# A change to a kernel

A Trainium2 kernel in raw Bass. Each change is traced through the code before it is run; then its result is given, and at the end why.

## The inputs

From the reference program:

~~~python
D_MODEL = 1024
BATCH = 1
SEQ = 512
DEPTH = 1
GRID_W = 64
NA_HEADS = 8
NA_HEAD_DIM = 64
NA_WIDTH = NA_HEADS * NA_HEAD_DIM
WIN_H_MAX = 8
WIN_W = 16
GLA_HEADS = 4
GLA_DK = 64
GLA_DV = 128
GLA_KEY_WIDTH = GLA_HEADS * GLA_DK
GLA_VAL_WIDTH = GLA_HEADS * GLA_DV
GLA_GATE_RANK = 16
GLA_GATE_NORMALIZER = 16.0
GLA_CHUNK = 64
MIX_WIDTH = NA_WIDTH + GLA_VAL_WIDTH
IN_SIZES = (NA_WIDTH, NA_WIDTH, NA_WIDTH, GLA_KEY_WIDTH, GLA_KEY_WIDTH, GLA_VAL_WIDTH, GLA_VAL_WIDTH, GLA_GATE_RANK, GLA_GATE_RANK)
IN_PROJ_WIDTH = sum(IN_SIZES)
N_GROUPS = 4
EXPERTS_PER_GROUP = 8
N_EXPERTS = N_GROUPS * EXPERTS_PER_GROUP
TOP_K_IN_GROUP = 2
D_FF_EXPERT = 512
RMS_EPS = 1e-6
kernel_name = 'hybrid_na_gla_hiermoe_encoder'
_drawn_inputs = setup_inputs
def setup_inputs(seed: int = 0) -> dict:
    key = jax.random.key(seed)
    ks = jax.random.split(key, 20)
    nrm = lambda k, shape, scale: jax.random.normal(k, shape, jnp.float32) * scale
    L = DEPTH
    return {
        'x': nrm(ks[0], (BATCH, SEQ, D_MODEL), 1.0),
        'norm_mix_g': 1.0 + nrm(ks[1], (L, D_MODEL), 0.01),
        'w_in': nrm(ks[2], (L, D_MODEL, IN_PROJ_WIDTH), D_MODEL ** -0.5),
        'w_g2_f': nrm(ks[3], (L, GLA_GATE_RANK, GLA_KEY_WIDTH), GLA_GATE_RANK ** -0.5),
        'b_g_f': nrm(ks[4], (L, GLA_KEY_WIDTH), 0.1),
        'w_g2_b': nrm(ks[5], (L, GLA_GATE_RANK, GLA_KEY_WIDTH), GLA_GATE_RANK ** -0.5),
        'b_g_b': nrm(ks[6], (L, GLA_KEY_WIDTH), 0.1),
        'gla_norm_g': 1.0 + nrm(ks[7], (L, GLA_DV), 0.01),
        'rpb': nrm(ks[8], (L, NA_HEADS, 2 * WIN_H_MAX - 1, 2 * WIN_W - 1), 0.02),
        'w_out': nrm(ks[9], (L, MIX_WIDTH, D_MODEL), MIX_WIDTH ** -0.5),
        'norm_ffn_g': 1.0 + nrm(ks[10], (L, D_MODEL), 0.01),
        'w_grp': nrm(ks[11], (L, D_MODEL, N_GROUPS), D_MODEL ** -0.5),
        'b_grp': nrm(ks[12], (L, N_GROUPS), 0.01),
        'w_exp': nrm(ks[13], (L, D_MODEL, N_EXPERTS), D_MODEL ** -0.5),
        'b_exp': nrm(ks[14], (L, N_EXPERTS), 0.01),
        'w_gate': nrm(ks[15], (L, N_EXPERTS, D_MODEL, D_FF_EXPERT), D_MODEL ** -0.5),
        'w_up': nrm(ks[16], (L, N_EXPERTS, D_MODEL, D_FF_EXPERT), D_MODEL ** -0.5),
        'w_down': nrm(ks[17], (L, N_EXPERTS, D_FF_EXPERT, D_MODEL), D_FF_EXPERT ** -0.5),
        'final_norm_g': 1.0 + nrm(ks[18], (D_MODEL,), 0.01),
    }
def setup_inputs(seed=0):
    import zlib
    import numpy as np
    out = dict(_drawn_inputs(seed))
    spreads = {}
    factors = {'norm_mix_g': 2.865,
     'b_g_f': 2.755,
     'gla_norm_g': 6.659,
     'rpb': 8.0,
     'norm_ffn_g': 3.817,
     'b_grp': 5.223,
     'b_exp': 5.499,
     'final_norm_g': 5.814}
    for name, (base, spread) in spreads.items():
        noise = np.random.default_rng([zlib.crc32(name.encode()), seed]).standard_normal(out[name].shape)
        drawn = base * np.exp(spread * noise) if base else spread * noise
        out[name] = __import__('jax').numpy.asarray(drawn.astype(out[name].dtype))
    for name, factor in factors.items():
        out[name] = (out[name] * factor).astype(out[name].dtype)
    return out
~~~

## The kernel

This version passes the check below. Parts that the changes do not touch are left out, as marked.

~~~python
from contextlib import ExitStack
import concourse.bass as bass
from concourse import mybir
ALU = mybir.AluOpType
ACT = mybir.ActivationFunctionType
AX = mybir.AxisListType
F32 = mybir.dt.float32
BF16 = mybir.dt.bfloat16
U32 = mybir.dt.uint32
I32 = mybir.dt.int32
P = 128
D = 1024
T = 512
TT = T // P
KC = D // P
GRID_W = 64
ROWS = T // GRID_W
WIN_W = 16
NA_HEADS, NA_DIM = 8, 64
PAIRS = NA_HEADS // 2
BLK_W = P // ROWS
BLOCKS = GRID_W // BLK_W
KEY_W = 2 * BLK_W
NKEY = KEY_W * ROWS
KEY_START = [min(max(b * BLK_W - WIN_W // 2, 0), GRID_W - KEY_W) for b in range(BLOCKS)]
BIAS_VAR = [0, 1, 1, 2]
RPB_H, RPB_W = 2 * ROWS - 1, 2 * WIN_W - 1
RPB_RUN = RPB_W * (ROWS - 1) + KEY_W + WIN_W
RPB_PAD = WIN_W
GLA_HEADS, DK, DV = 4, 64, 128
CHUNK = 64
NCH = T // CHUNK
HP = GLA_HEADS // 2
RANK = 16
GROUPS, PER_GROUP = 4, 8
EXPERTS = GROUPS * PER_GROUP
FF = 512
FC = FF // P
SLOTS = 64
RING = 3
UNITS = 10
SETS = 4
LAST = EXPERTS - 1
PIECES = 4
EPS = 1e-6
NEG = -1e30
LOWEST = -3e38
UNIT_BANKS = 2
GV_UNITS = range(5, 9)
GR_FIRST = range(9, 9 + UNIT_BANKS)
V_BANKS = [6, 7, 0, 1]
GLA_BANK = [0] * 6 + [2, 3]
POOL_TILES = 2
Y_BANK = [7, 1]
IN_NQ, IN_NK, IN_NV, IN_GQK, IN_GV, IN_GR, IN_LR = 0, 512, 1024, 1536, 2048, 2560, 3072
def unit_bank(n):
    return 2 + n - GV_UNITS[0] if n in GV_UNITS else n % UNIT_BANKS
def ff_chunk(k):
    return slice(256 * (k // 2) + k % 2, 256 * (k // 2) + 256, 2)
def words(kib):
    return int(kib * 256)
def mixer_and_moe(nc, x, rpb, w_in, w_g2, b_g, gla_g, g_mix, w_out, g_ffn, g_ffn_T, w_r, b_r, w_gate, w_up, w_down, g_fin,
                  c_small, c_mask, c_scan, c_tok, out, limit=SLOTS):
    with ExitStack() as ctx:
        arena = ctx.enter_context(nc.sbuf_tensor("arena", [P, words(219)], F32))
        pbank = [ctx.enter_context(nc.psum_tensor(f"bank{i}", [P, 512], F32)) for i in range(8)]
        upper_b = ctx.enter_context(nc.sbuf_tensor("upper_b", [P, P], BF16))
        ones_b = ctx.enter_context(nc.sbuf_tensor("ones_b", [P, P], BF16))
        both_b = ctx.enter_context(nc.sbuf_tensor("both_b", [P, TT, EXPERTS], BF16))
        y_tok = nc.dram_tensor("y_tok", [2 * T * 2, D // 2], F32).ap()
        def sem(name):
            return ctx.enter_context(nc.semaphore(name))
        def at(kib, *shape):
            n = 1
            for s in shape:
                n *= s
            v = arena[:, words(kib):words(kib) + n]
            if len(shape) == 2:
                return v.rearrange("p (a b) -> p a b", b=shape[1])
            if len(shape) == 3:
                return v.rearrange("p (a b c) -> p a b c", b=shape[1], c=shape[2])
            return v
        hT = at(0, KC, T)
        w_buf = [at(16, KC, 512), at(32, KC, 512)]
        bias = at(48, NA_HEADS, 3, NKEY)
        na_v = at(72, 2 * BLOCKS - 1, 512)
# ... lines 87 to 92 left out
        xs = at(102, TT, D)
        gb = at(102, 4, T)
        k_rows = at(102, 4, TT, P)
        q_rel = at(110, 4, T)
        rpb_run = at(118, NA_HEADS, RPB_RUN)
        k_rel = at(118, 4, T)
        o_junk = at(118, 16, DV)
        vT = at(110, PAIRS, T)
        k_dec = at(126, 4, T)
        o_rows = at(126, TT, 512)
        w_og = [at(102, KC // 4, D), at(179, KC // 4, D)]
        w_on = at(112, KC // 2, D)
        q_exp = at(134, 4, T)
        scan_keep = at(140, T)
# ... lines 107 to 130 left out
        def take(n):
            v = small[:, pos[0]:pos[0] + n]
            pos[0] += n
            return v
        ident, upper, causal, iota = take(128), take(128), take(64), take(SLOTS)
# ... lines 136 to 149 left out
        def rtake(*shape):
            n = 1
            for s in shape:
                n *= s
            v = rt[:, rpos[0]:rpos[0] + n]
            rpos[0] += n
            assert rpos[0] <= 768
            if len(shape) == 2:
                v = v.rearrange("p (a b) -> p a b", b=shape[1])
            return v
# ... lines 160 to 176 left out
        def gate_unit(e):
            return at(unit_kib[3 * e % UNITS], KC, FF)
        def up_unit(e):
            return at(unit_kib[(3 * e + 1) % UNITS], KC, FF)
        def wrapped(e):
            return 3 * e % UNITS == UNITS - 1
        def gate_and_up(e, k, cols):
            gate = gate_unit(e)[:, k, cols]
            step = words(unit_kib[(3 * e + 1) % UNITS] - unit_kib[3 * e % UNITS])
            return bass.AP(gate.tensor, gate.offset, [gate.ap[0], [step, 2], gate.ap[-1]])
        def down_unit(e):
            return at(unit_kib[(3 * e + 2) % UNITS], FC, D)
# ... lines 189 to 218 left out
        xT_done, hT_act, hT_vec = sem("xT_done"), sem("hT_act"), sem("hT_vec")
        unit_done, unit_evicted = sem("unit_done"), sem("unit_evicted")
        gates_done, z_done, abs_done, expa_done = sem("gates_done"), sem("z_done"), sem("abs_done"), sem("expa_done")
        softp_done, g_done, scan_done, d1_done = sem("softp_done"), sem("g_done"), sem("scan_done"), sem("d1_done")
        e12_done, q_rel_done, k_rel_done, d3_done = sem("e12_done"), sem("q_rel_done"), sem("k_rel_done"), sem("d3_done")
        e3_done, dec_done, e4_done = sem("e3_done"), sem("dec_done"), sem("e4_done")
        k_dec_done, q_exp_done = sem("k_dec_done"), sem("q_exp_done")
        r_step, rg_done, bias_done = sem("r_step"), sem("rg_done"), sem("bias_done")
        kT_done, k_rows_done, scores_done = sem("kT_done"), sem("k_rows_done"), sem("scores_done")
        st_zero, sb_copied, st_done = sem("st_zero"), sem("sb_copied"), sem("st_done")
        state_done, state_used = sem("state_done"), sem("state_used")
        o_done, oss_done, oms_done, oroot_done = sem("o_done"), sem("oss_done"), sem("oms_done"), sem("oroot_done")
        orstd_done, y_done, yg_done, yg_evicted = sem("orstd_done"), sem("y_done"), sem("yg_done"), sem("yg_evicted")
        v_done, v_act, v_vec = sem("v_done"), sem("v_act"), sem("v_vec")
        s_done, s_added, nmax_done = sem("s_done"), sem("s_added"), sem("nmax_done")
        exp_done, rsum_done, p_scaled = sem("exp_done"), sem("rsum_done"), sem("p_scaled")
        pT_done, pT_evicted, pv_done, yn_evicted = sem("pT_done"), sem("pT_evicted"), sem("pv_done"), sem("yn_evicted")
        wout_in, g2_in, gf_in = sem("wout_in"), sem("g2_in"), sem("gf_in")
        wo_done, x1_done = sem("wo_done"), sem("x1_done")
        xr_done, res_pool = sem("xr_done"), sem("res_pool")
# ... lines 239 to 268 left out
        def x1_by_chunk(t):
            return x1[:, t].rearrange("p (q k) -> p k q", k=KC)
# ... lines 271 to 273 left out
        groups = [("lr", None, IN_LR), ("gqk", 0, IN_GQK), ("gv", 1, IN_GV), ("gr", 0, IN_GR),
                  ("nq", 1, IN_NQ), ("nk", 0, IN_NK), ("nv", 1, IN_NV)]
        @block.sync
        def _(sp):
# ... lines 278 to 285 left out
            for g in (1, 2):
                sp.dma_start(w_buf[groups[g][1]], win_d[:, :, groups[g][2]:groups[g][2] + 512]).then_inc(win_in[g], 16)
            for h in range(NA_HEADS):
                run = bass.AP(rpb.tensor, h * RPB_H * RPB_W, [[1, BLK_W], [RPB_W, ROWS], [1, RPB_RUN]])
                sp.dma_start(rpb_run[:, h], run).then_inc(bias_in, 16)
            sp.dma_start(mask.rearrange("p a b -> p (a b)"), c_mask).then_inc(bias_in, 16)
            sp.dma_start(scan_keep, c_scan).then_inc(late_in, 16)
            sp.dma_start(gla_gb, gla_g.broadcast_to((P, DV))).then_inc(late_in, 16)
            sp.dma_start(b_r_sb, b_r.broadcast_to((P, GROUPS + EXPERTS))).then_inc(late_in, 16)
            sp.dma_start(tok_c, c_tok).then_inc(late_in, 16)
            for g in range(3, 7):
                sp.wait_ge(unit_done, 1 + 4 * (g - 2))
                sp.dma_start(w_buf[groups[g][1]], win_d[:, :, groups[g][2]:groups[g][2] + 512]).then_inc(win_in[g], 16)
            sp.wait_ge(state_done, NCH - 1)
            sp.dma_start(w_og[0], wout_d[:, KC // 2:3 * KC // 4]).then_inc(wog_in, 16)
# ... lines 301 to 306 left out
            def flat(w):
                return w.rearrange("p k f -> p (k f)")
            def load_g(e):
                sp.dma_start(flat(gate_unit(e)), flat(wg_d[e])).then_inc(wg_in[e % SETS], 16)
            def load_u(e):
                sp.dma_start(flat(up_unit(e)), flat(wu_d[e])).then_inc(wu_in[e % SETS], 16)
            def load_d(e):
                sp.dma_start(down_unit(e).rearrange("p (h c) d -> p h (c d)", h=2), wd_d[e]).then_inc(wd_in[e % SETS], 16)
            sp.wait_ge(unit_done, 25)
            load_g(0)
            load_u(0)
            load_d(0)
            sp.wait_ge(yg_done, GLA_HEADS)
            sp.wait_ge(v_done, 2 * BLOCKS - 1)
            sp.dma_start(w_on, wout_d[:, 0:KC // 2]).then_inc(wout_in, 16)
            sp.wait_ge(pv_done, 4 * PAIRS)
            sp.wait_ge(og_done, 2 * TT)
            load_g(1)
            load_u(1)
            load_d(1)
# ... lines 327 to 333 left out
            for part in range(2):
                sp.wait_ge(gu_done if part else gu_half_done, 1)
                sp.dma_start(up_unit(3)[:, halves[part]], wu_d[3][:, halves[part]]).then_inc(wu_in[3], 16)
            load_d(3)
# ... lines 338 to 354 left out
            for k in range(2):
                for s in range(RING):
                    sp.wait_ge(y_stored[s], 16 * len(range(s, EXPERTS - 1 + k, RING)))
                for t in range(TT):
                    sp.dma_start(got[k][:, t], y_tok_d[k, t]).then_inc(later_in[t] if k else sooner_in, 16)
            sp.wait_ge(most_done, 1)
            general = sp.value_load(most[0:1, 0:1], min_val=0, max_val=T)
# ... lines 362 to 379 left out
        def _(pe):
# ... lines 381 to 387 left out
            count = [0]
            def unit(lhs, rhs):
                n = count[0]
                if n in GV_UNITS:
                    pe.wait_ge(z_done, n - GV_UNITS[0] + 1)
                elif n in GR_FIRST:
                    pe.wait_ge(unit_evicted, n - len(GV_UNITS) - UNIT_BANKS + 1)
                elif n >= UNIT_BANKS:
                    pe.wait_ge(unit_evicted, n - UNIT_BANKS + 1)
                for k in range(KC):
                    m = pe.matmul(pbank[unit_bank(n)][:], lhs(k), rhs(k), start=(k == 0), stop=(k == KC - 1))
                m.then_inc(unit_done, 1)
                count[0] += 1
            def weights_stationary(g, m):
                w = w_buf[groups[g][1]]
                unit(lambda k: w[:, k, m * P:(m + 1) * P], lambda k: hT[:, k])
            def tokens_stationary(g, t):
                w = w_buf[groups[g][1]]
                unit(lambda k: hT[:, k, t * P:(t + 1) * P], lambda k: w[:, k])
            pe.wait_ge(win_in[0], 16)
            for k in range(KC):
                j = 32 * (k % 4)
                pe.wait_ge(hT_act if k % 2 else hT_vec, k // 2 + 1)
                m = pe.matmul(pbank[0][j:j + 32], w_lr[:, k], hT[:, k], start=(k < 4), stop=(k >= 4))
            m.then_inc(unit_done, 1)
            count[0] += 1
            pe.wait_ge(win_in[1], 16)
            weights_stationary(1, 0)
            pe.wait_ge(unit_evicted, 1)
            pe.wait_ge(consts_in, 48)
            for m in range(4):
# ... lines 419 to 435 left out
            def scores(d):
                for j in range(NCH // 2):
                    for hp in range(HP):
                        for n in (2 * j, 2 * j + 1):
                            for par in range(2):
                                rows = slice(64 * par, 64 * par + 64)
                                c = (hp * (NCH // 2) + j) * CHUNK
                                mm = pe.matmul(pbank[2 + 2 * d + par][64 * (n % 2):64 * (n % 2) + 64, c:c + CHUNK],
                                               k_rel[rows, 2 * d + hp, n * CHUNK:(n + 1) * CHUNK],
                                               q_rel[rows, 2 * d + hp, n * CHUNK:(n + 1) * CHUNK], start=True, stop=True)
                mm.then_inc(scores_done, 1)
            for d in range(2):
                scores(d)
# ... lines 449 to 475 left out
            def o_bank(t, par):
                return pbank[2 + 2 * par + t // 2]
            def o_cols(t, hp):
                return slice((t % 2) * 256 + hp * DV, (t % 2) * 256 + (hp + 1) * DV)
# ... lines 480 to 500 left out
            NU = PAIRS * BLOCKS
            def na_scores(i):
                pair, b = divmod(i, BLOCKS)
                if i >= 2:
                    pe.wait_ge(s_added, 2 * (i - 1))
                for par in range(2):
                    rows = slice(64 * par, 64 * par + 64)
                    k0 = KEY_START[b] * ROWS
                    mm = pe.matmul(pbank[2 + 2 * (i % 2) + par][:, 0:NKEY], na_q[rows, pair, b * P:(b + 1) * P],
                                   na_k[rows, pair, k0:k0 + NKEY], start=True, stop=True)
                mm.then_inc(s_done, 1)
            pe.wait_ge(win_in[6], 16)
            for m in range(2):
                weights_stationary(6, m)
            pe.wait_ge(y_done, 16)
            pe.wait_ge(unit_evicted, 21)
            na_scores(0)
            na_scores(1)
            for h in range(GLA_HEADS):
                if h >= 2:
                    pe.wait_ge(yg_evicted, h - 1)
                for t in range(TT):
                    mm = pe.transpose(pbank[6 + h % 2][:, t * P:(t + 1) * P], o_rows[:, t, h * DV:(h + 1) * DV], ident)
                mm.then_inc(yg_done, 1)
            for m in range(2, 4):
                weights_stationary(6, m)
            na_scores(2)
            na_scores(3)
            pe.wait_ge(unit_evicted, 25)
            pe.wait_ge(yg_evicted, GLA_HEADS)
            for i in range(2 * BLOCKS - 1):
                if i >= 4:
                    pe.wait_ge(v_vec if i % 2 else v_act, i // 2 - 1)
                for m in range(PAIRS):
                    mm = pe.transpose(pbank[V_BANKS[i % 4]][:, m * P:(m + 1) * P], vT[:, m, i * 64:i * 64 + P], ident)
                mm.then_inc(v_done, 1)
            pe.wait_ge(v_act, BLOCKS - 1)
            def gla_share(n):
                j, part = divmod(n, 2)
                if n == 0:
                    pe.wait_ge(wog_in, 32)
                if part == 0:
                    if GLA_BANK[j]:
                        pe.wait_ge(s_added, 2 * (NU - 1))
                    elif j >= 1:
                        pe.wait_ge(og_added, j)
                t, half = divmod(j, 2)
                for k in (2 * part, 2 * part + 1):
                    mm = pe.matmul(pbank[GLA_BANK[j]][:], yT[:, KC // 2 + k, t * P:(t + 1) * P],
                                   w_og[part][:, k % 2, half * 512:(half + 1) * 512], start=(k == 0), stop=(k == KC // 2 - 1))
                if part == 1:
                    mm.then_inc(og_done, 1)
            for i in range(2, NU + 4):
# ... lines 554 to 566 left out
                                              probs[u % 4][:, par, c * P:(c + 1) * P], ident)
                    mm.then_inc(pT_done, 1)
                if 0 <= i - 3 < NU:
                    u = i - 3
                    pair, b = divmod(u, BLOCKS)
                    pe.wait_ge(pT_evicted, u + 1)
                    if u == 0:
                        pe.wait_ge(v_act, BLOCKS)
                        pe.wait_ge(v_vec, BLOCKS - 1)
                    if b == 0 and pair >= 2:
                        pe.wait_ge(yn_evicted, pair - 1)
                    v0 = KEY_START[b] * ROWS // 64
                    for c in range(2):
                        for par in range(2):
                            h = 2 * pair + par
# ... lines 582 to 587 left out
            def out_proj(t, half):
                if t >= 2:
                    pe.wait_ge(x1_done, 2 * (t - 2) + half + 1)
                for k in range(KC // 2):
                    mm = pe.matmul(pbank[2 * (t % 2) + half][:], yT[:, k, t * P:(t + 1) * P],
                                   w_on[:, k, half * 512:(half + 1) * 512], start=(k == 0), stop=(k == KC // 2 - 1))
                mm.then_inc(wo_done, 1)
            def x1_T(t):
                pe.wait_ge(x1_done, 2 * (t + 1))
                if t >= 1:
                    pe.wait_ge(h2T_act, t)
                    pe.wait_ge(h2T_vec, t)
                for k in range(KC):
                    mm = pe.transpose(pbank[4 + k // 4][:, (k % 4) * P:(k % 4 + 1) * P], x1[:, t, k * P:(k + 1) * P], ident)
                mm.then_inc(h2T_done, 1)
            def router(t):
                pe.wait_ge(h2T_act, t + 1)
                pe.wait_ge(h2T_vec, t + 1)
                if t >= 2:
                    pe.wait_ge(lg_evicted, t - 1)
                for k in range(KC):
                    mm = pe.matmul(pbank[6 + t % 2][:, 0:GROUPS + EXPERTS], hT2[t % 2][:, k], wr_sb[:, k],
                                   start=(k == 0), stop=(k == KC - 1))
                mm.then_inc(lg_done, 1)
            pe.wait_ge(yn_evicted, PAIRS)
            pe.wait_ge(wout_in, 16)
            pe.wait_ge(og_added, 6)
            def keep_clock(n):
                for _ in range(n):
                    pe.matmul(pbank[1][:, 0:P], ident, ident, start=True, stop=True)
# ... lines 618 to 644 left out
            def pick_rows(e, t0, t1):
                if t0 == 0:
                    pe.wait_ge(picked, e + 1)
                for t in range(t0, t1):
                    for k in range(KC):
                        for i in range(3):
                            mm = pe.matmul(pbank[3][:, k * SLOTS:(k + 1) * SLOTS], h2_part[t][i][:, k], pick[e % RING][:, t],
                                           start=(t == 0 and k == 0 and i == 0), stop=(t == TT - 1 and k == KC - 1 and i == 2))
                if t1 == TT:
                    mm.then_inc(xt_done, 1)
# ... lines 655 to 673 left out
            def hidden_T(e):
                pe.wait_ge(hid_done, e + 1)
                pe.nop(nofuse=True)
                for cc in range(2):
                    mm = pe.transpose(pbank[4][:, cc * P:(cc + 1) * P], hid[e % RING][:, cc:256:2], ident)
                mm.then_inc(ht_done, 1)
            def down(e):
                pe.wait_ge(ht_evicted, e + 1)
                if e < LAST:
                    pe.wait_ge(wd_in[e % SETS], 16 * (e // SETS) + 16)
                for kc in range(FC):
                    if e == LAST and kc % 2 == 0:
                        pe.wait_ge(last_d_in[kc // 2], 16)
                    for half in range(2):
                        mm = pe.matmul(pbank[5 + e % RING][64 * half:64 * half + 64, :], hidT[:, kc % 2, kc // 2],
                                       down_unit(e)[:, kc, half * 512:(half + 1) * 512],
                                       start=(kc == 0), stop=(kc == FC - 1))
                mm.then_inc(d_done, 1)
            def destinations():
                pe.wait_ge(rows_split, 1)
                for k in range(2):
                    for t in range(TT):
                        for half in range(2):
                            mm = pe.matmul(pbank[7][64 * half:64 * half + 64, 0:2 * EXPERTS], by_slot[k][:, t],
                                           by_expert[k][:, t].rearrange("p a e -> p (a e)"),
                                           start=(k == 0 and t == 0), stop=(k == 1 and t == TT - 1))
                mm.then_inc(rows_summed, 1)
# ... lines 701 to 750 left out
        def _(act):
            def scaled_copy(dst, src, scale):
                return nc.scalar.activation(dst, src, ACT.Identity, scale=scale)
# ... lines 754 to 759 left out
            for k in range(1, KC, 2):
                act.wait_ge(xT_done, k + 1)
                scaled_copy(hT[:, k], pbank[k][:], gmix[:, k:k + 1]).then_inc(hT_act, 1)
            def gla_q_evict(n, m):
                act.wait_ge(unit_done, n + 1)
                dst = gq[:, m] if m < HP else gk[:, m - HP]
                scaled_copy(dst, pbank[n % 2][:], DK ** -0.5 if m < HP else 1.0).then_inc(unit_evicted, 1)
            def gv_evict(n, t):
                act.wait_ge(unit_done, n + 1)
                nc.scalar.copy(gv[:, t], pbank[unit_bank(n)][:]).then_inc(unit_evicted, 1)
            act.wait_ge(sumsq_done, TT)
            act.wait_ge(unit_done, 1)
            nc.scalar.copy(lr, pbank[0][:]).then_inc(unit_evicted, 1)
            gla_q_evict(1, 0)
            for m in range(4):
# ... lines 775 to 800 left out
            for t in range(TT):
                act.wait_ge(unit_done, 10 + t)
                nc.scalar.copy(rg[:, t], pbank[(9 + t) % 2][:])
                nc.scalar.activation(r_exp[:, t], pbank[(9 + t) % 2][:], ACT.Exp, scale=-1.0).then_inc(unit_evicted, 1)
            act.wait_ge(dec_done, 2)
            act.wait_ge(e4_done, 1)
            for m in range(4):
                act.wait_ge(kT_done, m + 1)
                nc.scalar.copy(k_rows[:, m].rearrange("p t j -> p (t j)"), pbank[6 + m % 2][:]).then_inc(k_rows_done, 1)
            act.wait_ge(scores_done, 2)
            act.wait_ge(st_zero, 1)
            for par in range(2):
# ... lines 813 to 816 left out
            for m in range(4):
                act.wait_ge(unit_done, 14 + m)
                nc.scalar.activation(na_q[:, m].rearrange("p (w r) -> p w r", r=ROWS),
                                     pbank[(13 + m) % 2][:].rearrange("p (r w) -> p w r", w=GRID_W),
                                     ACT.Identity, scale=NA_DIM ** -0.5).then_inc(unit_evicted, 1)
            act.wait_ge(k_dec_done, 1)
            for m in range(4):
                act.wait_ge(unit_done, 18 + m)
                nc.scalar.copy(na_k[:, m].rearrange("p (w r) -> p w r", r=ROWS),
                               pbank[(17 + m) % 2][:].rearrange("p (r w) -> p w r", w=GRID_W)).then_inc(unit_evicted, 1)
            def o_slice(t, h):
                hp, par = divmod(h, 2)
                c0 = (t % 2) * 256 + hp * DV
                return pbank[2 + 2 * par + t // 2][:, c0:c0 + DV]
            for t in range(TT):
                act.wait_ge(o_done, t // 2 * 2 + 2)
                for h in range(GLA_HEADS):
                    nc.scalar.activation(o_junk[:, 4 * t + h], o_slice(t, h), ACT.Square,
                                         accum_out=oss[:, t, h:h + 1]).then_inc(oss_done, 1)
            act.wait_ge(oms_done, 1)
            nc.scalar.activation(oroot, oss, ACT.Sqrt).then_inc(oroot_done, 1)
            def vT_evict(m):
                act.wait_ge(unit_done, 22 + m)
                nc.scalar.copy(vT[:, m].rearrange("p (w r) -> p w r", r=ROWS),
                               pbank[(21 + m) % 2][:].rearrange("p (r w) -> p w r", w=GRID_W)).then_inc(unit_evicted, 1)
            def na_exp(i):
                act.wait_ge(nmax_done, i + 1)
                for par in range(2):
                    nc.scalar.activation(probs[i % 4][:, par], probs[i % 4][:, par], ACT.Exp, bias=nmax[:, i, par:par + 1],
                                         accum_out=psum_[:, i, par:par + 1]).then_inc(exp_done, 1)
            vT_evict(0)
            vT_evict(1)
            for h in range(GLA_HEADS):
                act.wait_ge(yg_done, h + 1)
                nc.scalar.copy(yT[:, 4 + h], pbank[6 + h % 2][:]).then_inc(yg_evicted, 1)
            na_exp(0)
            na_exp(1)
            vT_evict(2)
            vT_evict(3)
            act.wait_ge(rg_done, TT)
            for i in range(0, 2 * BLOCKS - 1, 2):
                act.wait_ge(v_done, i + 1)
                nc.scalar.copy(na_v[:, i], pbank[V_BANKS[i % 4]][:]).then_inc(v_act, 1)
            NU = PAIRS * BLOCKS
            for i in range(2, NU + 4):
                if i - 2 < NU:
                    u = i - 2
                    act.wait_ge(pT_done, u + 1)
                    if u >= 2:
                        act.wait_ge(pv_done, u - 1)
                    nc.scalar.copy(probsT[u % 2].rearrange("p a b -> p (a b)"), pbank[6][:]).then_inc(pT_evicted, 1)
                if i < NU:
                    na_exp(i)
                if i >= 4 and (i - 4) % BLOCKS == BLOCKS - 1:
                    pair = (i - 4) // BLOCKS
                    act.wait_ge(pv_done, i - 3)
                    nc.scalar.copy(yT[:, pair].rearrange("p (r w) -> p w r", w=GRID_W),
                                   pbank[Y_BANK[pair % 2]][:].rearrange("p (w r) -> p w r", r=ROWS)).then_inc(yn_evicted, 1)
            def square(t):
                act.wait_ge(x1_done, 2 * (t + 1))
                nc.scalar.activation(junk2[t], x1[:, t], ACT.Square, accum_out=ssq2[:, t:t + 1]).then_inc(sumsq_done, 1)
            def square_root(t):
                act.wait_ge(ms_done, TT + t + 1)
                nc.scalar.activation(root2[:, t:t + 1], ssq2[:, t:t + 1], ACT.Sqrt).then_inc(root_done, 1)
            def x1_T_evict(t):
                act.wait_ge(h2T_done, t + 1)
                if t >= 2:
                    act.wait_ge(lg_done, t - 1)
                nc.scalar.copy(hT2[t % 2][:, 0:4].rearrange("p a b -> p (a b)"), pbank[4][:]).then_inc(h2T_act, 1)
            def hi(t, ks):
                act.wait_ge(sumsq_done, TT + t + 1)
                act.wait_ge(rstd_done, TT + t + 1)
                nc.scalar.activation(h2_part[t][0][:, ks], x1_by_chunk(t)[:, ks], ACT.Identity,
                                     scale=rstd2[:, t:t + 1]).then_inc(hi_done, 1)
            def mid(t, ks, rests):
                act.wait_ge(rest_done, rests)
                nc.scalar.copy(h2_part[t][1][:, ks], rest2[t % 2][:, ks]).then_inc(mid_done, 1)
            square(0)
            square_root(0)
# ... lines 896 to 919 left out
            def silu(e):
                act.wait_ge(gu_done, e + 1)
                nc.scalar.activation(hid[e % RING], pbank[e % RING][:, 0:256], ACT.Silu).then_inc(sil_done, 1)
            def hidden_T_evict(e):
                act.wait_ge(ht_done, e + 1)
                nc.scalar.copy(hidT.rearrange("p c h t -> p (c h t)"), pbank[4][:, 0:256]).then_inc(ht_evicted, 1)
            for e in range(EXPERTS):
                silu(e)
# ... lines 928 to 954 left out
        def _(dve):
            def tt(out_, a, b, op):
                return nc.vector.tensor_tensor(out_, a, b, op)
# ... lines 958 to 980 left out
            def spread(v, d, i):
                return v[:, d * half:(d + 1) * half, i:i + 1].broadcast_to((P, half, CHUNK))
# ... lines 983 to 986 left out
            def per_dir(v):
                return v.rearrange("p (d m) t -> p d (m t)", d=2)
            def same_dirs(v):
                return v.rearrange("p m t -> p (m t)").unsqueeze(1).broadcast_to((P, 2, HP * T))
            dve.wait_ge(e12_done, 1)
            dve.wait_ge(unit_evicted, 3)
            dve.wait_ge(xT_done, KC)
            tt(per_dir(q_rel), per_dir(gE), same_dirs(gq), ALU.mult).then_inc(q_rel_done, 1)
# ... lines 995 to 1000 left out
            for t in range(TT):
                dve.wait_ge(unit_evicted, 10 + t)
                nc.vector.tensor_scalar(r_exp[:, t], r_exp[:, t], 1.0, None, ALU.add).then_inc(r_step, 1)
                dve.wait_ge(r_step, 3 * t + 1)
# ... lines 1005 to 1009 left out
                rv = rg[:, t].rearrange("p (h v) -> p h v", v=DV)
                tt(rv, rv, gain, ALU.mult).then_inc(rg_done, 1)
            dve.wait_ge(sb_copied, 4)
            for par in range(2):
                for c in range(2):
                    cm = causal[64 * c:64 * c + 64].bitcast(U32).unsqueeze(1).broadcast_to((64, 8, CHUNK))
                    nc.vector.copy_predicated(st[64 * c:64 * c + 64, par * 8:par * 8 + 8, 64 * c:64 * c + 64], cm,
                                              pbank[2 + par][64 * c:64 * c + 64, :].rearrange("p (a i) -> p a i", i=CHUNK)
                                              ).then_inc(st_done, 1)
            dve.wait_ge(rg_done, TT)
            for s in range(NCH - 1):
                dve.wait_ge(state_done, min(s // 2 * 2 + 2, NCH - 1))
# ... lines 1022 to 1033 left out
            dve.wait_ge(oss_done, 16)
            nc.vector.tensor_scalar(oss, oss, 1.0 / DV, EPS, ALU.mult, ALU.add).then_inc(oms_done, 1)
            dve.wait_ge(oroot_done, 1)
            nc.vector.reciprocal(orstd, oroot).then_inc(orstd_done, 1)
            dve.wait_ge(orstd_done, 1)
            for t in range(TT):
                for h in range(GLA_HEADS):
                    hp, par = divmod(h, 2)
                    c0 = (t % 2) * 256 + hp * DV
                    nc.vector.scalar_tensor_tensor(o_rows[:, t, h * DV:(h + 1) * DV],
                                                   pbank[2 + 2 * par + t // 2][:, c0:c0 + DV], orstd[:, t, h:h + 1],
                                                   rg[:, t, h * DV:(h + 1) * DV], ALU.mult, ALU.mult).then_inc(y_done, 1)
            NU = PAIRS * BLOCKS
            nc.vector.tensor_copy(upper_b[:], upper).then_inc(router_ready, 1)
            nc.vector.memset(ones_b[:], 1.0).then_inc(router_ready, 1)
            dve.wait_ge(g2_in, 48)
            tt(wr_sb, wr_sb, gffn.unsqueeze(2).broadcast_to((P, KC, GROUPS + EXPERTS)), ALU.mult).then_inc(router_ready, 1)
            dve.wait_ge(bias_done, 3 * NA_HEADS)
            for i in range(NU + 5):
                if i == 2:
                    for v in range(1, 2 * BLOCKS - 1, 2):
                        dve.wait_ge(v_done, v + 1)
                        nc.vector.tensor_copy(na_v[:, v], pbank[V_BANKS[v % 4]][:]).then_inc(v_vec, 1)
                if i % 2 == 0 and i >= 6:
                    j = i // 2 - 3
                    dve.wait_ge(og_done, j + 1)
                    xv = x1[:, j // 2, (j % 2) * 512:(j % 2 + 1) * 512]
                    tt(xv, xv, pbank[GLA_BANK[j]][:], ALU.add).then_inc(og_added, 1)
                if i < NU:
# ... lines 1063 to 1078 left out
            def then(ins):
                n_step[0] += 1
                ins.then_inc(route_step, 1)
                dve.wait_ge(route_step, n_step[0])
# ... lines 1083 to 1125 left out
            def residual(t):
                for half in range(2):
                    dve.wait_ge(wo_done, 2 * t + half + 1)
                    xv = x1[:, t, half * 512:(half + 1) * 512]
                    tt(xv, xv, pbank[2 * (t % 2) + half][:], ALU.add).then_inc(x1_done, 1)
            def norm2(t):
                dve.wait_ge(sumsq_done, TT + t + 1)
                nc.vector.tensor_scalar(ssq2[:, t:t + 1], ssq2[:, t:t + 1], 1.0 / D, EPS, ALU.mult, ALU.add).then_inc(ms_done, 1)
                dve.wait_ge(root_done, TT + t + 1)
                nc.vector.reciprocal(rstd2[:, t:t + 1], root2[:, t:t + 1]).then_inc(rstd_done, 1)
            def x1_T_evict(t):
                dve.wait_ge(h2T_done, t + 1)
                if t >= 2:
                    dve.wait_ge(lg_done, t - 1)
                nc.vector.tensor_copy(hT2[t % 2][:, 4:8].rearrange("p a b -> p (a b)"), pbank[5][:]).then_inc(h2T_vec, 1)
            def rest(t, ks, his):
                dve.wait_ge(rstd_done, TT + t + 1)
                dve.wait_ge(hi_done, his)
                if t >= 2:
                    dve.wait_ge(parts_done, t - 1)
                nc.vector.scalar_tensor_tensor(rest2[t % 2][:, ks], x1_by_chunk(t)[:, ks], rstd2[:, t:t + 1],
                                               h2_part[t][0][:, ks], ALU.mult, ALU.subtract).then_inc(rest_done, 1)
# ... lines 1148 to 1170 left out
            def pick_slots(e):
                nc.vector.tensor_tensor(pick[e % RING], iota.unsqueeze(1).broadcast_to((P, TT, SLOTS)),
                                        code[:, :, e:e + 1].broadcast_to((P, TT, SLOTS)), ALU.is_equal).then_inc(picked, 1)
# ... lines 1174 to 1202 left out
            def rows_T_evict(e):
                dve.wait_ge(xt_done, e + 1)
                tt(xT, pbank[3][:].rearrange("p (k t) -> p k t", k=KC), gffn_pk.unsqueeze(2).broadcast_to((P, KC, SLOTS)),
                   ALU.mult).then_inc(xt_evicted, 1)
            def hidden(e):
                dve.wait_ge(sil_done, e + 1)
                tt(hid[e % RING], pbank[e % RING][:, 256:512], hid[e % RING], ALU.mult).then_inc(hid_done, 1)
            def y_evict(e):
                dve.wait_ge(d_done, e + 1)
                if e >= RING:
                    dve.wait_ge(y_stored[e % RING], 16 * (e // RING))
                nc.vector.tensor_copy(y_sb[e % RING], pbank[5 + e % RING][:]).then_inc(y_evicted, 1)
# ... lines 1215 to 1218 left out
            def join_destinations():
                dve.wait_ge(rows_summed, 1)
                nc.vector.scalar_tensor_tensor(tab_f, pbank[7][:, 0:EXPERTS], 256.0, half_col.broadcast_to((P, EXPERTS)),
                                               ALU.mult, ALU.add).then_inc(rows_joined, 1)
                dve.wait_ge(rows_joined, 1)
                tt(tab_f, tab_f, pbank[7][:, EXPERTS:2 * EXPERTS], ALU.add).then_inc(rows_joined, 1)
                dve.wait_ge(rows_joined, 2)
                nc.vector.tensor_copy(tab_u, tab_f).then_inc(dest_done, 1)
# ... lines 1227 to 1235 left out
            def final_norm(t):
                dve.wait_ge(sumsq_done, 2 * TT + t + 1)
                nc.vector.tensor_scalar(ssq3[:, t:t + 1], ssq3[:, t:t + 1], 1.0 / D, EPS, ALU.mult, ALU.add).then_inc(ms_done, 1)
                dve.wait_ge(root_done, 2 * TT + t + 1)
                nc.vector.reciprocal(rstd3[:, t:t + 1], root3[:, t:t + 1]).then_inc(rstd_done, 1)
                dve.wait_ge(rstd_done, 2 * TT + t + 1)
                if t >= POOL_TILES:
                    nc.vector.scalar_tensor_tensor(res[:, t], x2[:, t], rstd3[:, t:t + 1], gfb, ALU.mult,
                                                   ALU.mult).then_inc(res_done, 1)
# ... lines 1245 to 1247 left out
            with dve.If(general > limit):
                nc.vector.tensor_copy(ident_b, ident).then_inc(a_col, 1)
                dve.wait_ge(d_done, EXPERTS)
                for t in range(TT):
# ... lines 1252 to 1289 left out
        def _(pool):
            pool.wait_ge(bias_in, 16 * NA_HEADS + 16)
            for h in range(NA_HEADS):
                for v in range(3):
# ... lines 1294 to 1296 left out
                    nc.gpsimd.tensor_tensor(bias[:, h, v].rearrange("p (j r) -> p j r", r=ROWS), run,
                                            mask[:, v].rearrange("p (j r) -> p j r", r=ROWS), ALU.add).then_inc(bias_done, 1)
            pool.wait_ge(bias_done, 3 * NA_HEADS)
            pool.wait_ge(e12_done, 2)
            pool.wait_ge(unit_evicted, 5)
            def per_dir(v):
                return v.rearrange("p (d m) t -> p d (m t)", d=2)
            keys = gk.rearrange("p m t -> p (m t)").unsqueeze(1).broadcast_to((P, 2, HP * T))
            nc.gpsimd.tensor_tensor(per_dir(k_rel), per_dir(gz), keys, ALU.mult).then_inc(k_rel_done, 1)
            pool.wait_ge(e3_done, 1)
            nc.gpsimd.tensor_tensor(per_dir(k_dec), per_dir(gE), keys, ALU.mult).then_inc(k_dec_done, 1)
            pool.wait_ge(q_exp_done, 1)
            pool.wait_ge(k_dec_done, 1)
            nc.gpsimd.memset(st, 0.0).then_inc(st_zero, 1)
            for t in range(TT - 1):
                pool.wait_ge(mid_done, t + 1)
                nc.gpsimd.tensor_tensor(h2_part[t][2], rest2[t % 2], h2_part[t][1], ALU.subtract).then_inc(parts_done, 1)
            for h in range(2):
                pool.wait_ge(mid_done, TT + h)
                nc.gpsimd.tensor_tensor(h2_part[TT - 1][2][:, halves[h]], rest2[(TT - 1) % 2][:, halves[h]],
                                        h2_part[TT - 1][1][:, halves[h]], ALU.subtract).then_inc(parts_done, 1)
            last_row = EXPERTS * SLOTS - 1
            pool.wait_ge(dest_done, 1)
            for e in range(EXPERTS):
                pool.wait_ge(y_evicted, e + 1)
                nc.gpsimd.indirect_dma_start(y_tok, bass.IndirectOffsetOnAxis(ap=tab_u[:, e:e + 1], axis=0), y_sb[e % RING], None,
                                             bounds_check=last_row, oob_is_err=False).then_inc(y_stored[e % RING], 16)
            pool.wait_ge(gf_in, 16)
            for t in range(POOL_TILES):
                pool.wait_ge(xr_done, t + 1)
                nc.gpsimd.tensor_tensor(res[:, t], junk3[:, t], gfb, ALU.mult).then_inc(res_pool, 1)
def constants():
    import numpy as np
# ... lines 1330 to 1349 left out
def kernel(**inputs):
# ... lines 1351 to 1359 left out
    ins = {
# ... lines 1361 to 1363 left out
        "w_g2": np.tile(w_g2, (4, 1)),
# ... lines 1365 to 1377 left out
    for name, v in ins.items():
        v = np.ascontiguousarray(v)
        arrays["in_" + name] = v
        args.append(nc.dram_tensor("in_" + name, v.shape, mybir.dt.from_np(v.dtype), kind="ExternalInput").ap())
    args.append(nc.dram_tensor("out0", (1, T, D), F32, kind="ExternalOutput").ap())
# ... lines 1383 to 1385 left out
~~~

## The check

Each version is built for the chip and then run in the instruction-level simulator with its race detector on. The run must end, and the outputs must be finite and agree with the reference within bounds. A version can fail by a data race, a semaphore race, a deadlock, NaN or inf, wrong values, a read of memory that it has not written, or a refusal by the build. The simulator fills memory that was never written with NaN and refuses most reads of bytes that still belong to an earlier tile. The race detector takes semaphore waits and drains, with what follows from them, as order. Queue order serves between TensorE's matmuls and transposes, except in the row-tile case below; on another engine it does not order a compute instruction's write after an earlier compute instruction's read, whatever the distance. It also counts as data races, when nothing orders them, two engines on one PSUM bank and 32-partition quadrant, reads included; two matmuls from different row tiles of one tiling mode into one bank and quadrant; and two Pool instructions in which different Q7 cores both read or both write the same 16 partitions, the cores being counted from each operand's start partition. A wait on an engine's compute instruction covers its earlier compute instructions. Most reads of SBUF or PSUM bytes last written under another tensor's name are refused, padding included.

## Change 1, to the kernel above

~~~diff
--- before.py
+++ after.py
@@ -48,7 +48,6 @@
 UNIT_BANKS = 2
 GV_UNITS = range(5, 9)
 GR_FIRST = range(9, 9 + UNIT_BANKS)
-V_BANKS = [6, 7, 0, 1]
 GLA_BANK = [0] * 6 + [2, 3]
 POOL_TILES = 2
 Y_BANK = [7, 1]
@@ -96,8 +95,8 @@
         q_rel = at(110, 4, T)
         rpb_run = at(118, NA_HEADS, RPB_RUN)
         k_rel = at(118, 4, T)
-        o_junk = at(118, 16, DV)
-        vT = at(110, PAIRS, T)
+        o_junk = at(126, 16, DV)
+        hT_cols = at(110, KC, T)
         k_dec = at(126, 4, T)
         o_rows = at(126, TT, 512)
         w_og = [at(102, KC // 4, D), at(179, KC // 4, D)]
@@ -224,12 +223,13 @@
         e3_done, dec_done, e4_done = sem("e3_done"), sem("dec_done"), sem("e4_done")
         k_dec_done, q_exp_done = sem("k_dec_done"), sem("q_exp_done")
         r_step, rg_done, bias_done = sem("r_step"), sem("rg_done"), sem("bias_done")
+        cols_done = sem("cols_done")
         kT_done, k_rows_done, scores_done = sem("kT_done"), sem("k_rows_done"), sem("scores_done")
         st_zero, sb_copied, st_done = sem("st_zero"), sem("sb_copied"), sem("st_done")
         state_done, state_used = sem("state_done"), sem("state_used")
         o_done, oss_done, oms_done, oroot_done = sem("o_done"), sem("oss_done"), sem("oms_done"), sem("oroot_done")
         orstd_done, y_done, yg_done, yg_evicted = sem("orstd_done"), sem("y_done"), sem("yg_done"), sem("yg_evicted")
-        v_done, v_act, v_vec = sem("v_done"), sem("v_act"), sem("v_vec")
+        v_vec = sem("v_vec")
         s_done, s_added, nmax_done = sem("s_done"), sem("s_added"), sem("nmax_done")
         exp_done, rsum_done, p_scaled = sem("exp_done"), sem("rsum_done"), sem("p_scaled")
         pT_done, pT_evicted, pv_done, yn_evicted = sem("pT_done"), sem("pT_evicted"), sem("pv_done"), sem("yn_evicted")
@@ -317,7 +317,6 @@
             load_u(0)
             load_d(0)
             sp.wait_ge(yg_done, GLA_HEADS)
-            sp.wait_ge(v_done, 2 * BLOCKS - 1)
             sp.dma_start(w_on, wout_d[:, 0:KC // 2]).then_inc(wout_in, 16)
             sp.wait_ge(pv_done, 4 * PAIRS)
             sp.wait_ge(og_done, 2 * TT)
@@ -404,6 +403,9 @@
             def tokens_stationary(g, t):
                 w = w_buf[groups[g][1]]
                 unit(lambda k: hT[:, k, t * P:(t + 1) * P], lambda k: w[:, k])
+            def columns_stationary(g, b):
+                w = w_buf[groups[g][1]]
+                unit(lambda k: hT_cols[:, k, b * P:(b + 1) * P], lambda k: w[:, k])
             pe.wait_ge(win_in[0], 16)
             for k in range(KC):
                 j = 32 * (k % 4)
@@ -510,8 +512,9 @@
                                    na_k[rows, pair, k0:k0 + NKEY], start=True, stop=True)
                 mm.then_inc(s_done, 1)
             pe.wait_ge(win_in[6], 16)
-            for m in range(2):
-                weights_stationary(6, m)
+            pe.wait_ge(cols_done, KC)
+            for b in range(2):
+                columns_stationary(6, b)
             pe.wait_ge(y_done, 16)
             pe.wait_ge(unit_evicted, 21)
             na_scores(0)
@@ -522,19 +525,12 @@
                 for t in range(TT):
                     mm = pe.transpose(pbank[6 + h % 2][:, t * P:(t + 1) * P], o_rows[:, t, h * DV:(h + 1) * DV], ident)
                 mm.then_inc(yg_done, 1)
-            for m in range(2, 4):
-                weights_stationary(6, m)
+            for b in range(2, 4):
+                columns_stationary(6, b)
             na_scores(2)
             na_scores(3)
             pe.wait_ge(unit_evicted, 25)
             pe.wait_ge(yg_evicted, GLA_HEADS)
-            for i in range(2 * BLOCKS - 1):
-                if i >= 4:
-                    pe.wait_ge(v_vec if i % 2 else v_act, i // 2 - 1)
-                for m in range(PAIRS):
-                    mm = pe.transpose(pbank[V_BANKS[i % 4]][:, m * P:(m + 1) * P], vT[:, m, i * 64:i * 64 + P], ident)
-                mm.then_inc(v_done, 1)
-            pe.wait_ge(v_act, BLOCKS - 1)
             def gla_share(n):
                 j, part = divmod(n, 2)
                 if n == 0:
@@ -571,8 +567,7 @@
                     pair, b = divmod(u, BLOCKS)
                     pe.wait_ge(pT_evicted, u + 1)
                     if u == 0:
-                        pe.wait_ge(v_act, BLOCKS)
-                        pe.wait_ge(v_vec, BLOCKS - 1)
+                        pe.wait_ge(v_vec, 2 * BLOCKS - 2)
                     if b == 0 and pair >= 2:
                         pe.wait_ge(yn_evicted, pair - 1)
                     v0 = KEY_START[b] * ROWS // 64
@@ -835,28 +830,24 @@
                                          accum_out=oss[:, t, h:h + 1]).then_inc(oss_done, 1)
             act.wait_ge(oms_done, 1)
             nc.scalar.activation(oroot, oss, ACT.Sqrt).then_inc(oroot_done, 1)
-            def vT_evict(m):
-                act.wait_ge(unit_done, 22 + m)
-                nc.scalar.copy(vT[:, m].rearrange("p (w r) -> p w r", r=ROWS),
-                               pbank[(21 + m) % 2][:].rearrange("p (r w) -> p w r", w=GRID_W)).then_inc(unit_evicted, 1)
+            def v_evict(b):
+                act.wait_ge(unit_done, 22 + b)
+                nc.scalar.copy(na_v[:, 2 * b], pbank[(21 + b) % 2][:]).then_inc(unit_evicted, 1)
             def na_exp(i):
                 act.wait_ge(nmax_done, i + 1)
                 for par in range(2):
                     nc.scalar.activation(probs[i % 4][:, par], probs[i % 4][:, par], ACT.Exp, bias=nmax[:, i, par:par + 1],
                                          accum_out=psum_[:, i, par:par + 1]).then_inc(exp_done, 1)
-            vT_evict(0)
-            vT_evict(1)
+            act.wait_ge(rg_done, TT)
+            v_evict(0)
+            v_evict(1)
             for h in range(GLA_HEADS):
                 act.wait_ge(yg_done, h + 1)
                 nc.scalar.copy(yT[:, 4 + h], pbank[6 + h % 2][:]).then_inc(yg_evicted, 1)
             na_exp(0)
             na_exp(1)
-            vT_evict(2)
-            vT_evict(3)
-            act.wait_ge(rg_done, TT)
-            for i in range(0, 2 * BLOCKS - 1, 2):
-                act.wait_ge(v_done, i + 1)
-                nc.scalar.copy(na_v[:, i], pbank[V_BANKS[i % 4]][:]).then_inc(v_act, 1)
+            v_evict(2)
+            v_evict(3)
             NU = PAIRS * BLOCKS
             for i in range(2, NU + 4):
                 if i - 2 < NU:
@@ -1043,6 +1034,14 @@
                     nc.vector.scalar_tensor_tensor(o_rows[:, t, h * DV:(h + 1) * DV],
                                                    pbank[2 + 2 * par + t // 2][:, c0:c0 + DV], orstd[:, t, h:h + 1],
                                                    rg[:, t, h * DV:(h + 1) * DV], ALU.mult, ALU.mult).then_inc(y_done, 1)
+            def v_between(b):
+                dve.wait_ge(unit_evicted, 22 + b)
+                if b > 0:
+                    nc.vector.tensor_copy(na_v[64:128, 2 * b - 1], na_v[0:64, 2 * b]).then_inc(v_vec, 1)
+                if b < BLOCKS - 1:
+                    nc.vector.tensor_copy(na_v[0:64, 2 * b + 1], na_v[64:128, 2 * b]).then_inc(v_vec, 1)
+            v_between(0)
+            v_between(1)
             NU = PAIRS * BLOCKS
             nc.vector.tensor_copy(upper_b[:], upper).then_inc(router_ready, 1)
             nc.vector.memset(ones_b[:], 1.0).then_inc(router_ready, 1)
@@ -1051,9 +1050,8 @@
             dve.wait_ge(bias_done, 3 * NA_HEADS)
             for i in range(NU + 5):
                 if i == 2:
-                    for v in range(1, 2 * BLOCKS - 1, 2):
-                        dve.wait_ge(v_done, v + 1)
-                        nc.vector.tensor_copy(na_v[:, v], pbank[V_BANKS[v % 4]][:]).then_inc(v_vec, 1)
+                    v_between(2)
+                    v_between(3)
                 if i % 2 == 0 and i >= 6:
                     j = i // 2 - 3
                     dve.wait_ge(og_done, j + 1)
@@ -1308,6 +1306,12 @@
             pool.wait_ge(q_exp_done, 1)
             pool.wait_ge(k_dec_done, 1)
             nc.gpsimd.memset(st, 0.0).then_inc(st_zero, 1)
+            pool.wait_ge(scores_done, 2)
+            pool.wait_ge(hT_act, KC // 2)
+            pool.wait_ge(hT_vec, KC // 2)
+            for k in range(KC):
+                nc.gpsimd.tensor_copy(hT_cols[:, k].rearrange("p (w r) -> p w r", r=ROWS),
+                                      hT[:, k].rearrange("p (r w) -> p w r", w=GRID_W)).then_inc(cols_done, 1)
             for t in range(TT - 1):
                 pool.wait_ge(mid_done, t + 1)
                 nc.gpsimd.tensor_tensor(h2_part[t][2], rest2[t % 2], h2_part[t][1], ALU.subtract).then_inc(parts_done, 1)
~~~

### Trace

1. Hunks in order.
- `V_BANKS` removed.
- `o_junk` moves from 118 KiB to 126 KiB (16×128 words = 8 KiB, 126–134). `vT` is replaced by `hT_cols = at(110, KC, T)`, 4096 words = 16 KiB, 110–126.
- `cols_done` added; `v_done` and `v_act` removed.
- SP: `sp.wait_ge(v_done, 7)` before the `w_on` load removed.
- PE: `columns_stationary` added; units 21–24 use `hT_cols` as stationary operand behind `cols_done >= 8`. The V transposes and `pe.wait_ge(v_act, BLOCKS - 1)` are removed. The u == 0 wait becomes `v_vec >= 6`.
- ACT: `v_evict(b)` copies `pbank[(21+b)%2]` into `na_v[:, 2b]`; the `rg_done` wait moves ahead of it.
- DVE: `v_between` builds the odd `na_v` tiles from partition halves.
- Pool: eight copies `hT` → `hT_cols` after `scores_done >= 2`.

2. `o_junk` at 126–134 now lies exactly on `o_rows = at(126, TT, 512)` and on `k_dec`. Are ACT's junk writes ordered before DVE's `o_rows` writes? Each Square increments `oss_done`; DVE has `dve.wait_ge(oss_done, 16)` before the `scalar_tensor_tensor` into `o_rows`. That line closes it. Against `k_dec`: Pool's write is covered by `act.wait_ge(k_dec_done, 1)`. The visible reader side is the kT work signalled by `kT_done`, which ACT waits on up to 4 before these writes; any other TensorE reader precedes `o_done` in PE order, and ACT waits on `o_done`. Those PE lines (449–500) are left out.

3. Pool writes `hT_cols` over 110–126, the bytes of `q_rel` (110–118), `k_rel` and `rpb_run` (118–126). Earlier accesses: PE reads `q_rel` and `k_rel` in `scores`, closed by `pool.wait_ge(scores_done, 2)`. DVE's `q_rel` write precedes those reads. Pool's `rpb_run` reads are closed by `pool.wait_ge(bias_done, 24)`; its `k_rel` write precedes `scores`. The source `hT` is covered by `hT_act >= 4` and `hT_vec >= 4`. Both operands start at partition 0, so each Q7 core stays on its own 16 partitions; both are SBUF, legal for GpSimd. `k_rows` at 102–110 (2048 words) stops just short of 110. Of the printed tensors, `xs` (102–118) and `w_on` (112–128, step 7) also lie on 110–126; lines 87–92 and 107–130 are not printed.

4. Deadlock? Pool's copies need `scores_done`, which PE gives before lines 449–500; `st_zero` is issued before the new wait, so ACT is not held. PE's `cols_done >= 8` matches eight increments. `v_between(0)` waits `unit_evicted >= 22`, given by `v_evict(0)` after `unit_done >= 22`; unit 21 is issued before `pe.wait_ge(y_done, 16)`, and DVE has already produced the 16 `y_done` by then. `v_between(2/3)` at i == 2 wait for 24 and 25; `v_evict(2)` follows `na_exp(0/1)`, which need `nmax_done` from DVE's i = 0, 1. PE's units 23 and 24 wait `unit_evicted >= 22, 23`, already given. No cycle appears.

5. `v_vec` count: b=0 one copy, b=1 two, b=2 two, b=3 one: 6, equal to `2 * BLOCKS - 2`. All increments come from DVE, and the last follows `unit_evicted >= 25`, so the PV wait also covers all four ACT evictions. Layout: `hT_cols` holds tokens as (w r); tile 2b takes tokens 128b..128b+127, tile 2b+1 partitions 0:64 are tokens 128b+64.., taken from tile 2b's upper half, and partitions 64:128 come from tile 2b+2's lower half. This equals the old `vT[:, m, i*64:i*64+P]` window for i = 0..6. Each copy has one SBUF input, 64 partitions starting at 0 or 64; reads follow the ACT write through `unit_evicted`, and the writes go to disjoint halves. ACT writes even tiles only, so no overlap with these.

6. `na_v` (72–86 KiB) is now first written earlier, after `act.wait_ge(rg_done, TT)`, `oms_done` and `unit_done >= 22`. The old write was also behind the 16 `o_rows` writes. Which tensors share 72–86 is in left-out lines, so this is not decided here.

7. The `w_on` load writes `at(112, 4, 1024)`: 16 KiB, 112–128. It overlaps `hT_cols` on 112–126. The last PE readers of `hT_cols` are units 23 and 24, `for b in range(2, 4): columns_stationary(6, b)`, issued after the `yg_done` transposes. Is the DMA ordered after them without `v_done`? SP executes `sp.wait_ge(unit_done, 25)` earlier, before `load_g(0)`. Count: the lr unit is n=0, six groups of four give n=1..24, so 25 increments, the last on unit 24's final matmul. This closes the write-after-read on `hT_cols`, and through `cols_done` the Pool writes as well. The 126–128 part of `o_rows` is covered by `yg_done >= 4`, `o_junk` through `oss_done` → `y_done` → `yg_done`.

8. Waits lost with the transpose block concern banks 6, 7, 0, 1. Remaining: `pe.wait_ge(unit_evicted, 25)` and `pe.wait_ge(yg_evicted, GLA_HEADS)`. Unit 23 writes bank 1, unit 24 bank 0; ACT's reads of them are evictions 24 and 25, so `gla_share` into bank 0 and `Y_BANK` bank 1 come after. Banks 6 and 7 are last read by the `yT[:, 4+h]` copies, closed by `yg_evicted >= 4` before the probs transposes into bank 6 and PV into bank 7. DVE no longer reads these banks for V. The Trainium skill, "PSUM — Partial Sum Buffer", asks for guards per bank and quadrant between engines; these two waits supply them.

9. The removed `pe.wait_ge(v_act, 3)` also carried ACT's `rg_done >= 4` to PE. ACT now waits `rg_done` before `v_evict(0)`, so `unit_evicted >= 25` carries it. The DVE wait on `v_done` at i == 2 carried PE order for banks 2–5: DVE's score reads in lines 1063–1078 have their own `s_done` waits implied by `s_done` increments, but those lines are not printed.

10. `w_og[0]` (102–110) loads after `state_done >= 7`, outside 110–126, unchanged. Does the SP `load_*` of expert units overlap `hT_cols`? Expert 0's loads follow `unit_done >= 25`, which is after every read of it. `hT` is now last read by Pool (before `cols_done`) and units up to 20; both precede `unit_done >= 25`.

11. Weighing. No printed line shows a fault: counts match (8, 6, 25), layouts match, and every removed wait has a printed replacement. The riskiest new access is the `w_on` DMA over `hT_cols` at 112–126 with the `v_done` wait gone; `sp.wait_ge(unit_done, 25)` closes it. Residual risk lies in unprinted users of 110–126 and 72–86 KiB, which would show as a data race. The forecast is a pass.

Verdict before the run: it passes the check (chance of passing: 66 in 100).

### Result

The version passed the check.

## Why change 1 passed

A near version failed with a data race:

~~~text
PsumBankConflict: PSUM bank conflict (core 0): Activation READ(bank1) and the earlier DVE READ(bank1) both use PSUM bank 1, partitions 64-95, and nothing orders them: the earlier instruction is DVE instruction #94 and engine Activation is only synchronized with DVE instructions through #76.
Prior Instruction I-6514 : DVE TensorCopy wait:S[unit_done]>=22 out=[dt.float32@arena_set+18944:[[56064, 64], [1, 512]]] in=[dt.float32@bank1_set+32768:[[512, 64], [1, 512]]]  update:S[v_vec]++1
Current Instruction I-5940 : ACT TensorCopy wait:S[unit_done]>=22 out=[dt.float32@arena_set+18432:[[56064, 128], [1, 512]]] in=[dt.float32@bank1_set:[[512, 128], [1, 512]]]  update:S[unit_evicted]++1
~~~

From that version to this one:

~~~diff
--- before.py
+++ after.py
@@ -406,6 +406,4 @@
             def columns_stationary(g, b):
                 w = w_buf[groups[g][1]]
-                if b >= UNIT_BANKS:
-                    pe.wait_ge(v_vec, 2 * (b - UNIT_BANKS) + 1)
                 unit(lambda k: hT_cols[:, k, b * P:(b + 1) * P], lambda k: w[:, k])
             pe.wait_ge(win_in[0], 16)
@@ -538,5 +536,4 @@
                 if n == 0:
                     pe.wait_ge(wog_in, 32)
-                    pe.wait_ge(v_vec, 2 * BLOCKS - 2)
                 if part == 0:
                     if GLA_BANK[j]:
@@ -570,4 +567,6 @@
                     pair, b = divmod(u, BLOCKS)
                     pe.wait_ge(pT_evicted, u + 1)
+                    if u == 0:
+                        pe.wait_ge(v_vec, 2 * BLOCKS - 2)
                     if b == 0 and pair >= 2:
                         pe.wait_ge(yn_evicted, pair - 1)
@@ -1037,10 +1036,9 @@
                                                    rg[:, t, h * DV:(h + 1) * DV], ALU.mult, ALU.mult).then_inc(y_done, 1)
             def v_between(b):
-                dve.wait_ge(unit_done, 22 + b)
-                v = pbank[(21 + b) % 2]
+                dve.wait_ge(unit_evicted, 22 + b)
                 if b > 0:
-                    nc.vector.tensor_copy(na_v[64:128, 2 * b - 1], v[0:64, :]).then_inc(v_vec, 1)
+                    nc.vector.tensor_copy(na_v[64:128, 2 * b - 1], na_v[0:64, 2 * b]).then_inc(v_vec, 1)
                 if b < BLOCKS - 1:
-                    nc.vector.tensor_copy(na_v[0:64, 2 * b + 1], v[64:128, :]).then_inc(v_vec, 1)
+                    nc.vector.tensor_copy(na_v[0:64, 2 * b + 1], na_v[64:128, 2 * b]).then_inc(v_vec, 1)
             v_between(0)
             v_between(1)
~~~

The change leaves each V block in `pbank[(21 + b) % 2]`, and two engines need it: ACT for the even `na_v` tiles, DVE for the odd ones. It holds because ACT alone reads the bank. `v_between` waits on `dve.wait_ge(unit_evicted, 22 + b)` and copies from SBUF (`na_v[0:64, 2 * b]`, `na_v[64:128, 2 * b]`).

The near version had DVE read `v[64:128, :]` out of the bank behind `dve.wait_ge(unit_done, 22 + b)`. `v_evict` uses the same wait. For b = 0 the bank is 21 % 2 = 1. I-6514 (DVE) and I-5940 (ACT) both wait `unit_done>=22` and both read bank 1, partitions 64-95, with nothing ordering them.

The deciding rule is that two engines may not use one bank and 32-partition quadrant at once, reads included. The message applies it, and the Trainium skill, "PSUM — Partial Sum Buffer", agrees: ScalarE read against VectorE read raised the collision error on trn2, mostly with wrong data.

With ACT as sole reader, PE's reuse of banks 1 and 0 needs only `unit_evicted` (22, 23, then 25). The final count `v_vec >= 6` covers all seven tiles. The pass settles nothing about the chip (not run).

The trace in hindsight. Step 5 decided it: the DVE copies have an SBUF input and follow ACT through `unit_evicted`, and six increments meet `2 * BLOCKS - 2`. Step 8 closed the bank reuse and noted that DVE no longer reads these banks for V. The trace ranked the `w_on` load over `hT_cols` as riskiest; `sp.wait_ge(unit_done, 25)` does close it, but the near version broke on the shared PSUM read instead.

One detail is false: step 3 ends `rpb_run` at 126 KiB. It holds 8 × 265 = 2120 words, so it runs 72 words past 126 KiB, beyond `hT_cols` and into the bytes that `o_junk` now takes. This does no harm: Pool waits on `bias_done` before it writes `k_dec`, and ACT waits on `k_dec_done` before its `o_junk` writes.

Steps 2, 3, 6 and 9 rested on left-out lines, as did the placement of expert units and the last `hT` readers in step 10. The pass settles those doubts for the checker: no race on 110–126 KiB or on `na_v` at 72–86 KiB.

To carry over. When a change gives a matmul result in PSUM a second consumer on another engine, check that the second one either reads the first one's SBUF copy behind its eviction semaphore or is otherwise ordered against it per bank and quadrant. A shared wait on the producer's semaphore does not order two readers.
